# A change to a kernel

A Trainium2 kernel in Tile. Each change is traced through the code before it is run; then its result is given, and at the end why.

## The inputs

From the reference program:

~~~python
D_MODEL = 2048
BATCH = 1
SEQ = 512
DEPTH = 1
D_A = D_MODEL // 2
HEAD_SIZE = 64
N_HEADS_A = D_A // HEAD_SIZE
LORA_W = 64
LORA_A = 64
D_B = D_MODEL // 2
CONV_GROUPS = 16
CONV_WIDTH = 3
N_BRANCH = 2
RMS_EPS = 1e-6
GN_EPS = 64e-5
COLS_A = 3 * D_A + LORA_W + LORA_A
OFF_ZA = COLS_A
OFF_B = OFF_ZA + D_A
OFF_GATE = OFF_B + 4 * D_B
N_IN = OFF_GATE + N_BRANCH * D_MODEL
kernel_name = "hybrid_rwkv7_shortconv_gated_merge"
_drawn_inputs = setup_inputs
def setup_inputs(seed: int = 0) -> dict:
    key = jax.random.key(seed)
    ks = jax.random.split(key, 24)
    L, D = DEPTH, D_MODEL
    nrm = lambda k, s, sc: jax.random.normal(k, s, jnp.float32) * sc
    return {
        "x": nrm(ks[0], (BATCH, SEQ, D), 1.0),
        "c": nrm(ks[1], (BATCH, D), 1.0),
        "ada_w": nrm(ks[2], (L, D, 3 * D), 0.5 * D ** -0.5),
        "ada_b": nrm(ks[3], (L, 3 * D), 0.01),
        "pre_gain": 1.0 + nrm(ks[4], (L, D), 0.05),
        "post_gain": 1.0 + nrm(ks[5], (L, D), 0.05),
        "w_in": nrm(ks[6], (L, D, N_IN), D ** -0.5),
        "mu_shift": jax.random.uniform(ks[7], (L, COLS_A), jnp.float32),
        "w0": nrm(ks[8], (L, D_A), 1.0),
        "w2": nrm(ks[9], (L, LORA_W, D_A), 0.5 * LORA_W ** -0.5),
        "a0": nrm(ks[10], (L, D_A), 0.5),
        "a2": nrm(ks[11], (L, LORA_A, D_A), 0.5 * LORA_A ** -0.5),
        "k_k": 0.85 + nrm(ks[12], (L, D_A), 0.05),
        "k_a": 1.0 + nrm(ks[13], (L, D_A), 0.05),
        "r_k": nrm(ks[14], (L, N_HEADS_A, HEAD_SIZE), 0.1),
        "lnx_gain": 1.0 + nrm(ks[15], (L, D_A), 0.05),
        "lnx_bias": nrm(ks[16], (L, D_A), 0.01),
        "conv_w": nrm(ks[17], (L, CONV_WIDTH, D_B), CONV_WIDTH ** -0.5),
        "p_a": nrm(ks[18], (L, D_A, D), D_A ** -0.5),
        "p_b": nrm(ks[19], (L, D_B, D), D_B ** -0.5),
        "w_out": nrm(ks[20], (L, D, D), D ** -0.5),
    }
def setup_inputs(seed=0):
    import zlib
    import numpy as np
    out = dict(_drawn_inputs(seed))
    spreads = {}
    factors = {'ada_b': 4.421,
     'post_gain': 3.69,
     'w2': 3.985,
     'k_k': 36.959,
     'k_a': 4.656,
     'lnx_gain': 6.495,
     'lnx_bias': 51.062}
    for name, (base, spread) in spreads.items():
        noise = np.random.default_rng([zlib.crc32(name.encode()), seed]).standard_normal(out[name].shape)
        drawn = base * np.exp(spread * noise) if base else spread * noise
        out[name] = __import__('jax').numpy.asarray(drawn.astype(out[name].dtype))
    for name, factor in factors.items():
        out[name] = (out[name] * factor).astype(out[name].dtype)
    return out
~~~

## The kernel

This version passes the check below. Parts that the changes do not touch are left out, as marked.

~~~python
import math
from contextlib import ExitStack
import concourse.bass as bass
import concourse.tile as tile
from concourse import mybir
from concourse._compat import with_exitstack
F32 = mybir.dt.float32
F32R = mybir.dt.float32r
I32 = mybir.dt.int32
AF = mybir.ActivationFunctionType
ALU = mybir.AluOpType
PSUM = bass.MemoryType.PSUM
DRAM = bass.MemoryType.DRAM
P = 128
T = 512
D = 2048
KT = D // P
DA = 1024
NP = DA // P
NH = 2
HS = 64
C = 64
NC = T // C
HB = C // 2
RMS_EPS = 1e-6
GN_EPS = 64e-5
NQ = D // T
NG4 = 4
DECAY = math.exp(-0.5)
MAGIC = 0x5F3759DF
WAIT = dict(w=9.41, a=1.49, k=5.88, kk=8.64, g0=9.5, g=2.2, inv=80.0, p=2.0, y=2.0, t=1.3, z=1.3, u=2.0,
            s=4.4, n=25.0, b=12.0, b2=6.0)
STEP = 0.66
URGENT = 3000
T_R, T_K, T_V, T_LORA, T_ZA, T_BG, T_CG, T_HB, T_ZB, T_GA, T_GB = 0, 8, 16, 24, 25, 33, 41, 49, 57, 65, 81
NT_IN = 97
PRM = {}
# ... lines 38 to 42 left out
NPRM = _n
NY = 3
NYC = 10
NM = 42
NGB, NGA = 16, 14
BANKS = dict(mm=2, pg=2, pc=2, py=1, sm=1)
NR = 4
NTMP = 7
RAW = 4
GROUPS = ((0, 1, 0, 4), (0, 2, 4, 16), (1, 1, 0, 4), (2, 2, 0, 16), (4, 2, 0, 12), (6, 2, 0, 12), (4, 4, 12, 16),
          (8, 4, 0, 12), (12, 4, 0, 12))
NX = 3
NFULL = 2
KREST = 8
NXY = 0
FIRST = (T_R, T_K, T_V, T_LORA) + tuple(t + i for i in range(NX) for t in (T_CG, T_HB, T_BG, T_ZB))
NADA = 6
NOPEN = 3
NSEQ = 2
COST = dict(c=2.36, m=1.1, h=1.0, hi=0.68, lo=1.35, dve=0.72, pool=1.35, rate=380e3, lag=2.2, begin=25.0, late=3.6,
            ahead=0.7)
ALL = {getattr(mybir.EngineType, e) for e in ("PE", "DVE", "Activation", "Pool", "SP")}
@with_exitstack
def trunk(ctx: ExitStack, tc: tile.TileContext, xT_d, x_d, prm_d, crow_d, ada1_d, ada2_d, rows_d, w_d, lora_d, pa_d, pb_d,
          wo_d, out_d):
    nc = tc.nc
    V, A, G, TE, S = nc.vector, nc.scalar, nc.gpsimd, nc.tensor, nc.sync
    cst = ctx.enter_context(tc.tile_pool(name="cst", bufs=1))
    hp = ctx.enter_context(tc.tile_pool(name="hp", bufs=1))
    wp = ctx.enter_context(tc.tile_pool(name="wp", bufs=1))
    ev = ctx.enter_context(tc.tile_pool(name="ev", bufs=1))
    yp = ctx.enter_context(tc.tile_pool(name="yp", bufs=NY))
    dp = ctx.enter_context(tc.tile_pool(name="dp", bufs=2, space=DRAM))
    psp = {"mm": ctx.enter_context(tc.tile_pool(name="psp", bufs=1, space=PSUM))}
    psp["pg"] = psp["mm"]
    def bank(tag, name, n=T):
        return psp[tag].tile([P, T], F32, tag=tag, bufs=BANKS[tag], name=name)[:, 0:n]
    def yslot(name, dt=F32, pool=yp):
        return pool.tile([P, T], dt, tag="ys", name=name)
    prm = cst.tile([P, NPRM], F32, name="prm")
    A.dma_start(prm, prm_d)
    def pc(name, i, n=1):
        o = PRM[name] + i
        return prm[:, o:o + n]
    ident = cst.tile([P, P], F32, name="ident")
    G.memset(ident, 1.0)
    G.affine_select(ident, ident, [[-1, P]], ALU.is_equal, 0.0, base=0, channel_multiplier=1)
    ones = cst.tile([P, C], F32, name="ones")
    G.memset(ones, 1.0)
    hsum = ev.tile([P, T], F32, tag="cv", bufs=1, name="hsum")[:, 0:P]
# ... lines 93 to 95 left out
    hsumr = cst.tile([P, P], F32R, name="hsumr")
    V.tensor_copy(hsumr, hsum)
    gmask = cst.tile([P, P], F32, name="gmask")
    G.memset(gmask, 1.0)
    for r0 in (0, C):
# ... lines 101 to 103 left out
    twoid = cst.tile([P, C], F32, name="twoid")
    V.tensor_copy(twoid[0:C, :], ident[0:C, 0:C])
    V.tensor_copy(twoid[C:P, :], ident[C:P, C:P])
    omu = cst.tile([P, 25], F32, name="omu")
    V.tensor_scalar(omu, pc("mu", 0, 25), -1.0, 1.0, ALU.mult, ALU.add)
    hw0 = cst.tile([P, 16], F32, name="hw0")
    V.tensor_scalar(hw0, pc("w0", 0, 16), 0.5, None, ALU.mult)
    oka = cst.tile([P, 8], F32, name="oka")
    V.tensor_scalar(oka, pc("ka", 0, 8), -1.0, 1.0, ALU.mult, ALU.add)
    def hslot(name, dt=F32R):
        return hp.tile([P, T], dt, tag="h", bufs=2 * KT, name=name)
    hH, hL = [None] * KT, [None] * KT
    def rsqrt(y, s, u, it=3):
        V.tensor_scalar(y.bitcast(I32), s.bitcast(I32), 1, None, ALU.logical_shift_right)
        V.tensor_scalar(y.bitcast(I32), y.bitcast(I32), -1, MAGIC, ALU.mult, ALU.add)
        for _ in range(it):
            V.tensor_tensor(u, y, y, ALU.mult)
            V.scalar_tensor_tensor(u, u, -0.5, s, ALU.mult, ALU.mult)
            V.scalar_tensor_tensor(y, u, 1.5, y, ALU.add, ALU.mult)
    def split(H, L, src, eng=G):
        A.activation(H, src, AF.Copy)
        eng.tensor_tensor(L, src, H.bitcast(F32), ALU.subtract)
    def quarter(src, name):
        raw = wp.tile([P, 4, P], F32, tag="raw", bufs=RAW, name=f"raw_{name}")
        S.dma_start(raw, src)
        H = wp.tile([P, 4, P], F32R, tag="wH", bufs=4, name=f"wH_{name}")
        L = wp.tile([P, 4, P], F32R, tag="wL", bufs=4, name=f"wL_{name}")
        split(H, L, raw)
        return H, L
    def three(ps, wH, wL, xH, xL, start, stop):
        TE.matmul(ps, wH, xH, start=start, stop=False)
        TE.matmul(ps, wH, xL, start=False, stop=False)
        TE.matmul(ps, wL, xH, start=False, stop=stop)
    def product(ps, src, rH, rL, name):
        n = len(rH)
        for q in range(n // 4):
            H, L = quarter(src(q), f"{name}_{q}")
            for i in range(4):
                k = 4 * q + i
                three(ps, H[:, i, :], L[:, i, :], rH[k], rL[k], k == 0, k == n - 1)
    def drive(stream, sides):
        now = 0.0
        with tc.manual_schedule(engines={mybir.EngineType.PE}):
# ... lines 147 to 165 left out
    def evac_z(ps, name):
        th = ev.tile([P, T], F32, tag="th", bufs=1, name=f"th_{name}")
        A.activation(th, ps, AF.Tanh, scale=0.5)
        o = yslot(name)
        V.scalar_tensor_tensor(o, th, 1.0, ps, ALU.add, ALU.mult)
        return o
    cs = cst.tile([P, KT], F32, name="cs")
# ... lines 173 to 177 left out
    gp = mixers.enter_context(tc.tile_pool(name="gp", bufs=4))
    for i in range(1 + NX):
        g4 = gp.tile([P, 4, T], F32, tag="Gm", name=f"firsts{i}")
        first.update({t: g4[:, k, :] for k, t in enumerate(FIRST[4 * i:4 * i + 4])})
    yb_s = dp.tile([NP, P, T], F32, tag="yb", bufs=1, name="yb_s")
    hold = {}
    def use_cg(i, ps):
        cg = ev.tile([P, T], F32, tag="cv", bufs=1, name=f"cg{i}")
        A.activation(cg, ps, AF.Copy)
        hold["cg", i] = cg
    def use_hb(i, ps):
        u = ev.tile([P, T], F32, tag="u", bufs=1, name=f"u{i}")
        V.tensor_tensor(u, ps, hold.pop(("cg", i)), ALU.mult)
        v = ev.tile([P, T], F32, tag="cv", bufs=1, name=f"cv{i}")
        A.activation(v, u, AF.Copy, scale=pc("cw", 16 + i))
        V.scalar_tensor_tensor(v[:, 1:T], u[:, 0:T - 1], pc("cw", 8 + i), v[:, 1:T], ALU.mult, ALU.add)
        V.scalar_tensor_tensor(v[:, 2:T], u[:, 0:T - 2], pc("cw", i), v[:, 2:T], ALU.mult, ALU.add)
        hold["cv", i] = v
    def use_bg(i, ps):
        V.tensor_tensor(hold["cv", i], ps, hold["cv", i], ALU.mult)
    def use_zb(i, ps):
        yb = evac_z(ps, f"yb{i}")
        V.scalar_tensor_tensor(yb, hold.pop(("cv", i)), 0.5, yb, ALU.mult, ALU.mult)
        S.dma_start(yb_s[i], yb)
    USES = ((T_CG, use_cg), (T_HB, use_hb), (T_BG, use_bg), (T_ZB, use_zb))
    with tc.tile_pool(name="ap", bufs=1) as ap, tc.tile_pool(name="psa", bufs=1, space=PSUM) as psa:
# ... lines 204 to 206 left out
        crow = ap.tile([P, D], F32, tag="ada", bufs=NADA, name="crow")[0:1, :]
        A.dma_start(crow, crow_d)
        ada, accs = {}, {}
        def fetch(j, parts=(0, 1)):
            for i in parts:
                ada[j, i] = ap.tile([P, D], F32, tag="ada", bufs=NADA, name=f"ada{j}_{i}")
                S.dma_start(ada[j, i], ada1_d[j, i])
# ... lines 214 to 220 left out
        def load():
            k0, n, ts = blocks[len(raws)]
            raw = wp.tile([P, 4, P], F32, tag="raw", bufs=RAW, name=f"fraw{k0}_{ts[0]}")
            ts = sorted(ts)
            step = ts[1] - ts[0] if n < 4 else 1
            S.dma_start(raw.rearrange("p (i k) c -> p i k c", k=n),
                        w_d[ts[0]:ts[-1] + 1:step, k0 // 4, :, k0 % 4:k0 % 4 + n, :].rearrange("i p k c -> p i k c"))
            raws.append((raw, {t: n * i for i, t in enumerate(ts)}))
        def halve():
            k0, n, ts = blocks[len(loaded)]
            raw, at = raws[len(loaded)]
            H = wp.tile([P, 4, P], F32R, tag="wH", bufs=4, name=f"fH{k0}_{ts[0]}")
            L = wp.tile([P, 4, P], F32R, tag="wL", bufs=4, name=f"fL{k0}_{ts[0]}")
            split(H, L, raw)
            loaded.append((H, L, at))
        for _ in range(3):
            load()
        fetch(1)
        orow = ap.tile([P, P], F32, name="orow")[0:1, :]
        G.memset(orow, 1.0)
        ab1 = ap.tile([P, KT], F32, name="ab1")
        V.tensor_scalar(ab1, pc("ab", KT, KT), 1.0, None, ALU.add)
        V.tensor_tensor(ab1, ab1, pc("pre", 0, KT), ALU.mult)
        cth = ap.tile([P, D], F32, tag="ada", bufs=NADA, name="cth")[0:1, :]
        A.activation(cth, crow, AF.Tanh, scale=0.5)
        V.scalar_tensor_tensor(crow, cth, 1.0, crow, ALU.add, ALU.mult)
        csr = psa.tile([P, D], F32, name="csr")
        def columns(j, i):
            if i == 0:
                accs[j] = ap.tile([P, 2], F32, tag="acc", bufs=3, name=f"acc{j}")
            V.scalar_tensor_tensor(ada[j, i], ada[j, i], 0.5, csr, ALU.mult, ALU.mult, accum_out=accs[j][:, i:i + 1])
        xs, md = {}, {}
        def scales(j):
            md[j] = ap.tile([P, 2], F32, tag="md", bufs=3, name=f"md{j}")
            A.activation(md[j][:, 1:2], accs[j][:, 1:2], AF.Identity, bias=ab1[:, j:j + 1], scale=pc("pre", j))
            A.activation(md[j][:, 0:1], accs[j][:, 0:1], AF.Identity, bias=pc("ab", j))
        def modulate(j, rstd):
            xs[j] = ap.tile([P, T], F32, tag="t", bufs=3, name=f"xs{j}")
            V.scalar_tensor_tensor(xs[j], xT[j], md[j][:, 1:2], rstd, ALU.mult, ALU.mult)
            hH[j], hL[j] = hslot(f"hH{j}"), hslot(f"hL{j}")
            A.activation(hH[j], xs[j], AF.Identity, bias=md[j][:, 0:1])
        def lower(j):
            V.scalar_tensor_tensor(hL[j], xs.pop(j), md[j][:, 0:1], hH[j].bitcast(F32), ALU.add, ALU.subtract)
        pss = bank("mm", "pss")
        for k in range(KT):
            sq = ap.tile([P, T], F32, tag="t", bufs=3, name=f"sq{k}")
# ... lines 267 to 272 left out
        sums = ap.tile([P, T], F32, tag="t", bufs=3, name="sums")
# ... lines 274 to 278 left out
        ms = ap.tile([P, 3, 4], F32, name="ms")
        V.tensor_scalar(ms[:, 0], pst, 1.0 / (32 * D), RMS_EPS, ALU.mult, ALU.add)
        rsqrt(ms[:, 1], ms[:, 0], ms[:, 2])
        rsb = ap.tile([P, 4, P], F32, tag="t", bufs=3, name="rsb")
# ... lines 283 to 291 left out
        rstd = ap.tile([P, T], F32, name="rstd")
# ... lines 293 to 295 left out
        for _ in range(3):
# ... lines 297 to 302 left out
        ready, lands, cut = {0: now}, {1: now + 1.0, 2: now + 9.0, 3: now + 15.2}, {b: now + 0.4 * b for b in range(3)}
# ... lines 304 to 308 left out
        done, opened, units, at = 0, [], [], {}
# ... lines 310 to 312 left out
        def land(size):
            clk["dma"] = max(clk["dma"], now + COST["lag"]) + size / COST["rate"]
            return clk["dma"]
        def begins(e):
            w, j = e
            return max(clk["dve"], lands[j] if w[0] == "c" else at[e])
        def pump():
            while True:
# ... lines 321 to 329 left out
                elif prep and begins(prep[0]) <= now + COST["ahead"]:
                    w, j = prep.pop(0)
                    clk["dve"] = max(begins((w, j)), now - 0.3) + COST[w[0]]
                    if w == "m":
                        modulate(j, rstd)
                        clk["act"] = max(clk["act"], clk["dve"]) + COST["hi"]
                        at["h", j] = clk["act"]
                    elif w == "h":
                        lower(j)
                        ready[j] = clk["dve"] - 0.3
                    else:
                        columns(j, int(w[1]))
                        if w == "c1":
                            scales(j)
                            clk["act"] = max(clk["act"], clk["dve"]) + 0.4
                            at["m", j] = clk["act"]
                            if j + 3 < KT:
                                fetch(j + 3)
                                lands[j + 3] = land(2 * P * D * 4)
                else:
                    return
        def evict(t, k0, ps):
            if k0 == 0:
                A.activation(first[t], ps, AF.Copy)
                clk["act"] = max(clk["act"], now) + COST["hi"]
                return
            p = max(clk["pool"], max(clk["act"], now) + COST["hi"]) + COST["pool"]
            if p > now + COST["late"] or not prep:
                V.tensor_tensor(first[t], ps, first[t], ALU.add)
                clk["dve"] = max(clk["dve"], now) + COST["dve"]
            else:
                c = ap.tile([P, T], F32, tag="s", bufs=3, name=f"fs{k0}_{t}")
                A.activation(c, ps, AF.Copy)
                G.tensor_tensor(first[t], first[t], c, ALU.add)
                clk["act"] = max(clk["act"], now) + COST["hi"]
                clk["pool"] = p
        count = 0
        while units or opened:
            pump()
            u = next((u for u in opened if ready.get(u[3] + u[5], 1e9) <= now and u[3] + u[5] not in
                      [e[1] for e in prep if e[0] == "h"]), None)
            if u is None and units and len(opened) < NOPEN:
                b, t, k0, n = units[0]
                if cut.get(b, 1e9) <= now and k0 not in [e[1] for e in prep] and ready[k0] <= now:
                    units.pop(0)
                    u = [b, t, bank(("mm", "pg")[count % 2], f"fps{k0}_{t}"), k0, n, 0]
                    opened.append(u)
                    count += 1
            if u is None:
                now += 0.1
                continue
# ... lines 381 to 385 left out
            if u[5] == n:
                opened.remove(u)
                evict(t, k0, ps)
                left[b] -= 1
                while done < len(blocks) and left[done] == 0:
                    done += 1
        order.__exit__(None, None, None)
    psp["pc"] = psp["py"] = psp["sm"] = ctx.enter_context(tc.tile_pool(name="psq", bufs=1, space=PSUM))
    early = [("b", j, T_GB + j) for j in range(NGB)] + [("a", j, T_GA + j) for j in range(KT - NGA, KT)]
    gate_s = {e[:2]: k for k, e in enumerate(early)}
    th_s = dp.tile([len(early), P, T], F32, tag="th", bufs=1, name="th_s")
    ya_s = dp.tile([NP, P, T], F32, tag="ya", bufs=1, name="ya_s")
    with tc.tile_pool(name="rp", bufs=1) as rp:
        def tmp(name, dt=F32):
            return rp.tile([P, T], dt, tag="t", bufs=NTMP, name=name)
        def c3(t):
            return t.rearrange("p (c t) -> p c t", c=NC)
        def within(ps, w, H, L):
            TE.matmul(ps, w, H, start=True, stop=False)
            TE.matmul(ps, w, L, start=False, stop=True)
        def lerp(dst, ps, i):
            m = ev.tile([P, T], F32, tag="th", bufs=1, name=f"lm{i}")
            A.activation(m, ps, AF.Copy, scale=pc("mu", i))
            V.scalar_tensor_tensor(dst[:, 1:T], ps[:, 1:T], omu[:, i:i + 1], m[:, 0:T - 1], ALU.mult, ALU.add)
            V.tensor_scalar(dst[:, 0:1], ps[:, 0:1], omu[:, i:i + 1], None, ALU.mult)
        keep = rp.tile([P, NC // 4, C], F32, name="keep")
        G.memset(keep, 1.0)
# ... lines 413 to 419 left out
        laH = [rp.tile([P, T], F32R, name=f"laH{i}") for i in range(2)]
        laL = rp.tile([P, T], F32R, name="laL")
        wz = rp.tile([P, 2, P], F32R, name="wz")
        halves = (slice(0, HS), slice(HS, P))
        for i, b in enumerate(halves):
            A.activation(laH[i][b, :], la[b, :], AF.Copy)
            G.tensor_tensor(laL[b, :], la[b, :], laH[i][b, :].bitcast(F32), ALU.subtract)
            A.activation(wz[halves[1 - i], i], ident[halves[1 - i], :], AF.Copy, scale=0.0)
            A.activation(laH[i][halves[1 - i], :], twin[halves[1 - i], :], AF.Copy)
        def lowrank(ps, w, i):
            TE.matmul(ps, w, laH[i], start=True, stop=False)
            TE.matmul(ps, wz[:, i], laL, start=False, stop=True)
        def small(name):
            return bank("sm", f"ps_{name}")
        def prepare(j, got, out):
            n = f"_{j}"
            wa = rp.tile([P, 2, P], F32R, tag="wa", name="wa" + n)
            raw = tmp("raw" + n).rearrange("p (a b c) -> p a b c", a=2, b=2)
            S.dma_start(raw[:, 0], lora_d[j])
            for i, b in enumerate(halves):
                o = halves[1 - i]
                A.activation(wa[b, i], raw[b, 0, i], AF.Copy)
                A.activation(wz[b, i], raw[b, 0, i], AF.Copy)
                A.activation(raw[o, 1, i].bitcast(F32R), raw[o, 0, i], AF.Copy)
                G.tensor_tensor(wa[o, i], raw[o, 0, i], raw[o, 1, i], ALU.subtract)
            yield 0, WAIT["w"]
            psw = small("w" + n)
            lowrank(psw, wa[:, 0], 0)
            lw = tmp("lw" + n)
            A.activation(lw, psw, AF.Tanh, bias=hw0[:, j:j + 1], scale=0.5)
            V.tensor_scalar(lw, lw, -0.5 * DECAY, -0.5 * DECAY, ALU.mult, ALU.add)
            cum3 = c3(lw)
# ... lines 452 to 454 left out
            dec = rp.tile([P, NC, C + 1], F32, tag="dec", name="dec" + n)
            G.memset(dec[:, :, 0:1], 1.0)
            A.activation(dec[:, :, 1:C + 1], cum3, AF.Exp)
            A.activation(lw, lw, AF.Exp, scale=-1.0)
            end = rp.tile([P, NC], F32, tag="end", bufs=2, name="end" + n)
            A.activation(end.unsqueeze(2), dec[:, :, C:C + 1], AF.Copy)
            yield 0.5, WAIT["a"]
            psa = small("a" + n)
            lowrank(psa, wa[:, 1], 1)
            a = tmp("a" + n)
            A.activation(a, psa, AF.Tanh, bias=hw0[:, 8 + j:9 + j], scale=0.5)
            V.tensor_scalar(a, a, 0.5, 0.5, ALU.mult, ALU.add)
            while "k" not in got:
                yield 0, 0
            kr = got["k"]
            sq = tmp("sq" + n)
            A.activation(sq, kr, AF.Square, scale=pc("kk", j))
            sH, sL = tmp("sH" + n, F32R), tmp("sL" + n, F32R)
            split(sH, sL, sq)
            yield 0.5, WAIT["k"]
            psk = small("k" + n)
            within(psk, hsumr, sH, sL)
            V.tensor_scalar(sq, psk, 1e-24, None, ALU.max)
            kk = tmp("kk" + n)
            rsqrt(kk, sq, tmp("ku" + n))
            V.scalar_tensor_tensor(kk, kr, pc("kk", j), kk, ALU.mult, ALU.mult)
            u = tmp("u" + n)
            G.tensor_scalar(u, a, pc("ka", j), oka[:, j:j + 1], ALU.mult, ALU.add)
            V.tensor_tensor(kr, kr, u, ALU.mult)
            yield 0.5, WAIT["kk"]
            while "r" not in got or at["chain"] < j - 1:
                yield 0, 0
            rr, vv = got["r"], got["v"]
            AR = rp.tile([P, NC, P], F32, tag="AR", bufs=2, name="AR" + n)
            BK = blocks_of(j)
            V.tensor_tensor(a, kk, a, ALU.mult)
            for h, b in enumerate(halves):
                o = halves[1 - h]
                V.scalar_tensor_tensor(AR[b, :, b], c3(kk)[b], -1.0, dec[b, :, 0:C], ALU.mult, ALU.mult)
                V.tensor_tensor(BK[b, :, 0, b], c3(a)[b], cum3[b], ALU.mult)
                V.tensor_tensor(AR[b, :, o], c3(rr)[b], dec[b, :, 1:C + 1], ALU.mult)
                V.tensor_tensor(BK[b, :, 1, b], c3(kr)[b], cum3[b], ALU.mult)
            V.scalar_tensor_tensor(kr, rr, pc("rk", j), kr, ALU.mult, ALU.mult)
            bHL = tmp("bH" + n, F32R), tmp("bL" + n, F32R)
            out.update(AR=AR, end=end, vpad=got["vpad"])
            at["ops"] = j + 1
            yield 0, WAIT["b"]
            split(*bHL, kr)
            yield 0, WAIT["b2"]
            psb = small("b" + n)
            within(psb, hsumr, *bHL)
            bon = rp.tile([P, T], F32, tag="bon", bufs=2, name="bon" + n)
# ... lines 507 to 509 left out
        BKs = [rp.tile([P, NC, 2, P], F32, name="BK0"), gp.tile([P, NC, 2, P], F32, tag="Gm", name="BK1")]
        GG = rp.tile([P, 2, NC, P], F32, name="GG0")
        XB = rp.tile([P, NC, P], F32, name="XB")
        SB = rp.tile([P, 2, P], F32, name="SB")
        UB = rp.tile([P, P], F32, name="UB")
# ... lines 515 to 517 left out
        def room_of(name, zero=False):
            if name not in rooms:
                rooms[name] = gp.tile([P, 2, NC, P], F32, tag="Gm", name=name)
                if zero:
                    G.memset(rooms[name], 0.0)
            return rooms[name][:, 0], rooms[name][:, 1]
        def blocks_of(j):
            if j == 1:
                G.memset(BKs[1], 0.0)
            return BKs[j % 2]
        def invert(j, AR, out, **_):
            n = f"_{j}"
            yield 0, WAIT["g0"]
            GB, GK = room_of("GG") if j % 2 else (GG[:, 0], GG[:, 1])
            BK = BKs[j % 2]
            for c0 in (0, 4):
                for i, g in enumerate((GB, GK)):
                    pg = four("pg", f"pg{n}_{c0}_{i}")
                    for k in range(4):
                        TE.matmul(pg[:, k, :], BK[:, c0 + k, i, :], AR[:, c0 + k, :], start=True, stop=True)
                    V.tensor_tensor(g[:, c0:c0 + 4, :], pg, gmask.unsqueeze(1).to_broadcast([P, 4, P]), ALU.mult)
                    yield 0.9, WAIT["g"]
            NB = NH * NC * 2
            s1 = dp.tile([NH * NC, 2, HB, HB], F32, tag="s1", name="s1" + n)
# ... lines 542 to 545 left out
            M = rp.tile([P, NC * P], F32, tag="M", name="M" + n)
            wide = lambda r: M[r:r + NB].rearrange("p (a b) -> p a b", a=HB)
            part = lambda i, h: M[blk[h][1], i * NC * HB:(i + 1) * NC * HB].rearrange("p (c t) -> p c t", c=NC)
            X, XT = wide(0), wide(C)
            TT = M.rearrange("p (a b) -> p a b", a=HB)
            for g in range(NG4):
                S.dma_start(TT[g * NB:(g + 1) * NB], s1.rearrange("q b s t -> (q b) s t"))
            Xg = rp.tile([P, HB, HB // NG4], F32, tag="Xg", name="Xg" + n)
# ... lines 554 to 556 left out
            for s in range(HB - 1):
                m, u = HB - 1 - s, s // NG4 + 1
                w = rp.tile([P, 76], F32, tag="invt", name=f"invt{n}_{s}")[:, 0:m * u].rearrange(
                    "p (t j) -> p t j", t=m)
                V.tensor_tensor(w, TT[:, s, s + 1:HB].unsqueeze(2).to_broadcast([P, m, u]),
                                Xg[:, s, 0:u].unsqueeze(1).to_broadcast([P, m, u]), ALU.mult)
                V.tensor_tensor(Xg[:, s + 1:HB, 0:u], Xg[:, s + 1:HB, 0:u], w, ALU.add)
            for g in range(NG4):
# ... lines 565 to 567 left out
            s2 = dp.tile([NH * NC, 2, HB, HB], F32, tag="s2", name="s2" + n)
            S.dma_start(s2.rearrange("q b t j -> (q b) t j"), X)
            s3 = dp.tile([NH * NC, 2, HB, HB], F32, tag="s3", name="s3" + n)
# ... lines 571 to 576 left out
            def lower(name, left, right):
                ps = [bank("pg", f"{name}{h}{n}", NC * HB).rearrange("p (c t) -> p c t", c=NC) for h in range(NH)]
                for c in range(NC):
                    for h in range(NH):
                        l, r = left(h, c), right(h, c)
                        row = h * C + (HB if name == "py" else 0)
                        TE.matmul(ps[h][blk[h][1], c, :], l, r, start=True, stop=True,
                                  tile_position=(row, h * C + HB))
                return ps
            ps = lower("pw", lambda h, c: GB[blk[h][0], c, blk[h][1]], lambda h, c: XB[blk[h][0], c, blk[h][0]])
            for h in range(NH):
                A.activation(part(0, h), ps[h][blk[h][1]], AF.Copy)
            yield 0.6, WAIT["p"]
            ps = lower("py", lambda h, c: part(1, h)[:, c, :], lambda h, c: part(0, h)[:, c, :])
            for h in range(NH):
                A.activation(XB[blk[h][1], :, blk[h][0]], ps[h][blk[h][1]], AF.Copy)
            out.update(GB=GB, GK=GK)
            yield 0.6, WAIT["y"]
        def four(tag, name):
            return bank(tag, name).rearrange("p (a b) -> p a b", a=4)
        def chunks(j, AR, GB, GK, bon, end, vpad, za, **_):
            n = f"_{j}"
            VB, YB = room_of("VY", True)
            Z, Kt = room_of("ZK")
            BK = BKs[j % 2]
            for c0 in (0, 4):
                cs4 = slice(c0, c0 + 4)
                for i in range(2):
                    pt = four("pg", f"pt{n}_{c0}_{i}")
                    for k in range(4):
                        TE.transpose(pt[:, k, :], BK[:, c0 + k, i, :], ident)
                    if i:
                        A.activation(Kt[:, cs4, :], pt, AF.Copy)
                    else:
                        for b in halves:
                            A.activation(GB[b, cs4, b], pt[b, :, b], AF.Copy)
                yield 0.9, WAIT["t"]
            for c0, m in ((0, 4), (4, 4), (8, 1)):
                pv = four("pg", f"pv{n}_{c0}")
                for k in range(m):
                    TE.transpose(pv[:, k, :], vpad[:, (c0 + k) * C:(c0 + k + 2) * C], ident)
                for h, b in enumerate(halves):
                    k0, k1 = max(c0 + h - 1, 0), min(c0 + m + h - 1, NC)
                    if k0 < k1:
                        w0 = k0 + 1 - h - c0
                        A.activation(VB[b, k0:k1, b], pv[b, w0:w0 + k1 - k0, b], AF.Copy)
                yield 0.12 * m, WAIT["t"]
            at["turned"] = j + 1
            turned.add(j)
            for c0 in (0, 4):
                pz = four("pg", f"pz{n}_{c0}")
                for k in range(4):
                    TE.matmul(pz[:, k, :], XB[:, c0 + k, :], GB[:, c0 + k, :], start=True, stop=True)
                A.activation(Z[:, c0:c0 + 4, :], pz, AF.Copy)
                yield 0.9, WAIT["z"]
            yt = tmp("yt" + n).rearrange("p (c v) -> p c v", c=NC)
            for c in range(NC):
                if c % 4 == 0:
                    p1, p2 = four("pc", f"p1{n}_{c}"), four("py", f"p2{n}_{c}")
                o1, o2 = p1[:, c % 4, :], p2[:, c % 4, :]
                S0, S1 = SB[:, c % 2, :], SB[:, (c + 1) % 2, :]
# ... lines 638 to 640 left out
                for b in halves:
                    A.activation(UB[b, b], o1[b, b], AF.Copy)
                if c < NC - 1:
                    TE.matmul(o2, Kt[:, c, :], VB[:, c, :], start=True, stop=False)
# ... lines 645 to 648 left out
                if c < NC - 1:
                    for b in halves:
                        A.activation(S1[b, b], o2[b, b], AF.Copy, scale=end[b, c:c + 1])
                if c % 4 == 3:
                    for h in range(NH):
                        b, o = halves[h], halves[1 - h]
                        A.activation(yt[o, c - 3:c + 1, :], p1[o, :, b], AF.Copy)
                        V.tensor_tensor(yt[o, c - 3:c + 1, :], p2[o, :, b], yt[o, c - 3:c + 1, :], ALU.add)
                yield 0.22, WAIT["s"]
            at["chain"] = j + 1
            st = rp.tile([P, 4, NC], F32, tag="st", name="st" + n)
            m, s, rs, ru = (st[:, i, :] for i in range(4))
            V.tensor_reduce(m, yt, mybir.AxisListType.X, ALU.add)
            V.tensor_scalar(m, m, 1.0 / HS, None, ALU.mult)
            V.tensor_tensor(yt, yt, m.unsqueeze(2).to_broadcast([P, NC, C]), ALU.subtract)
            sq = tmp("ysq" + n).rearrange("p (c v) -> p c v", c=NC)
            A.activation(sq, yt, AF.Square)
            V.tensor_reduce(s, sq, mybir.AxisListType.X, ALU.add)
            V.tensor_scalar(s, s, 1.0 / HS, GN_EPS, ALU.mult, ALU.add)
            rsqrt(rs, s, ru)
            for h in range(NH):
                b, o = halves[h], halves[1 - h]
                V.tensor_tensor(YB[o, :, b], yt[o], rs[o].unsqueeze(2).to_broadcast([C, NC, C]), ALU.mult)
            yield 0.0, WAIT["n"]
            yps = bank("pc", "y" + n)
            for c in range(NC):
                TE.matmul(yps[:, c * C:(c + 1) * C], YB[:, c, :], twoid, start=True, stop=True)
            y = tmp("y" + n)
            A.activation(y, yps, AF.Identity, bias=pc("lb", j), scale=pc("lg", j))
            G.tensor_tensor(y, y, bon, ALU.add)
            yield 1.8, 0.0
# ... lines 680 to 685 left out
        def col(t, name, use, k0=0):
            ps = bank("mm", f"ps_{name}")
            for q in range(k0 // 4, KT // 4):
                H, L = quarter(w_d[t, q], f"{name}_{q}")
                for i in range(4):
                    k = 4 * q + i
                    three(ps, H[:, i, :], L[:, i, :], hH[k], hL[k], k == k0, k == KT - 1)
                    if k < KT - 1:
                        yield
            with tc.high_priority(offset=URGENT // 2):
                use(ps)
            yield
        za, rkv, ops = {}, [dict() for _ in range(NP)], [dict() for _ in range(NP)]
        def use_rkv(j, t, ps):
            if t // NP == 2:
                pad = rp.tile([P, T + 2 * C], F32, tag="v", bufs=2, name=f"v{t}")
                d = pad[:, C:C + T]
            else:
                d = rp.tile([P, T], F32, tag="rk", bufs=2, name=f"rk{t}")
            lerp(d, ps, t)
            if t // NP == 2:
                G.memset(pad[:, 0:C], 0.0)
                G.memset(pad[:, C + T:], 0.0)
                rkv[j]["vpad"] = pad
            rkv[j]["rkv"[t // NP]] = d
        def use_conv(i, t, f, ps):
            if i < NX:
                V.tensor_tensor(first[t], ps, first[t], ALU.add)
                ps = first[t]
            f(i, ps)
            if i < NX and f is use_zb:
                at["extra"] += 1
        def use_za(j, ps):
            za[j] = evac_z(ps, f"za{j}")
        def use_gate(k, ps):
            th = yslot(f"th{k}")
            A.activation(th, ps, AF.Tanh, scale=0.5)
            S.dma_start(th_s[k], th)
        for t in (T_K, T_V, T_R):
            use_rkv(0, t, first[t])
# ... lines 726 to 729 left out
        convs = [(t + i, f, i) for i in range(NFULL, NP) for t, f in USES]
        gates = list(range(NP))
        waiting = list(early)
        turned, begun = set(), {0}
        at = {"ops": 0, "inv": 0, "chunks": 0, "extra": 0, "turned": 0, "chain": 0}
        def room(j):
            return at["ops"] >= j and (j < NR - 2 or j - (NR - 2) in turned)
        def main():
            while triples or convs or gates or waiting:
                if triples and at["extra"] == NX - NFULL and (triples[0][1] != T_K or room(triples[0][0])):
                    j, t = triples.pop(0)
                    begun.add(j)
                    yield from col(t + j, f"c{t + j}", lambda ps: use_rkv(j, t + j, ps))
                elif gates and gates[0] <= at["chunks"] + (0 if convs else 1):
                    j = gates.pop(0)
                    yield from col(T_ZA + j, f"c{T_ZA + j}", lambda ps: use_za(j, ps))
                elif convs:
                    t, f, i = convs.pop(0)
                    yield from col(t, f"c{t}", lambda ps: use_conv(i, t, f, ps), KREST if i < NX else 0)
                elif waiting:
                    b, j, t = waiting.pop(0)
                    yield from col(t, f"c{t}", lambda ps: use_gate(gate_s[b, j], ps))
                else:
                    yield True
        def side(name, behind, make):
            for j in range(NP):
                while not behind(j):
                    yield 0, 0
                yield from make(j)
                at[name] = j + 1
        drive(main(), [
            [side("chunks", lambda j: at["inv"] > j and "bon" in ops[j], lambda j: chunks(j, za=za, **ops[j])),
             0.0, URGENT],
            [side("inv", lambda j: at["ops"] > j,
                  lambda j: invert(j, out=ops[j], **ops[j])), 0.0, 0],
            [side("ops", lambda j: j in begun, lambda j: prepare(j, rkv[j], ops[j])), 0.0, 0]])
    mixers.close()
    with tc.tile_pool(name="mp", bufs=1) as mp, tc.tile_pool(name="yc", bufs=NYC) as yc:
        def mslot(name, dt=F32):
            return mp.tile([P, T], dt, tag="ms", bufs=NM, name=name)
        def tanh_gate(j, tg, name, slot):
            ps1 = bank("mm", f"pg_{name}{j}")
            product(ps1, lambda q: w_d[tg + j, q], hH, hL, f"g{name}{j}")
            th = slot(f"th_{name}{j}")
            A.activation(th, ps1, AF.Tanh, scale=0.5)
            return th
        def gated(j, tg, p_d, yH, yL, name):
            if (name, j) in held:
                th = held.pop((name, j))
            elif (name, j) in gate_s:
                th = ev.tile([P, T], F32, tag=("th", "cv")[j % 2], bufs=1, name=f"th_{name}{j}")
                S.dma_start(th, th_s[gate_s[name, j]])
            else:
                th = tanh_gate(j, tg, name, lambda nm: ev.tile([P, T], F32, tag="th", bufs=1, name=nm))
            ps2 = bank("pg", f"py_{name}{j}")
            product(ps2, lambda q: p_d[j, q], yH, yL, f"p{name}{j}")
            return th, ps2
        held = {("a", 0): tanh_gate(0, T_GA, "a", mslot)}
        bHL = [(mslot(f"bH{i}", F32R), mslot(f"bL{i}", F32R)) for i in range(NP)]
        for i in range(NP):
            yb = yslot(f"yb{i}", pool=yc)
            S.dma_start(yb, yb_s[i])
            split(*bHL[i], yb, V)
        bH, bL = zip(*bHL)
        gg = [mslot(f"gg{n}") for n in range(NQ)]
        onesr = mp.tile([P, P], F32R, name="onesr")
        for i in range(2):
            V.tensor_copy(onesr[:, i * C:(i + 1) * C], ones)
        rows, gates, gsum = {}, {}, {}
        def gate_load(e):
            rows[e] = mslot(f"gr{e}")
            S.dma_start(rows[e], ada2_d[e % KT, :, e // KT * T:(e // KT + 1) * T])
        def gate_add(e):
            n, kk = e // KT, e % KT
            if kk:
                V.scalar_tensor_tensor(gsum[n], rows.pop(e), cs[:, kk:kk + 1], gsum[n], ALU.mult, ALU.add)
            else:
                gsum[n] = bank(("pc", "pc", "py", "mm")[n], f"gsum{n}")
                V.tensor_scalar(gsum[n], rows.pop(e), cs[:, 0:1], None, ALU.mult)
        def gate_split(n):
            gates[n] = mslot(f"gH{n}", F32R), mslot(f"gL{n}", F32R), mslot(f"row{n}_0"), mslot(f"row{n}_1")
            for i in range(2):
                S.dma_start(gates[n][2 + i], rows_d[i:i + 1, n * T:(n + 1) * T].to_broadcast([P, T]))
            split(gates[n][0], gates[n][1], gsum.pop(n), V)
        def gate_row(n):
            pg = bank("sm" if n < NQ - 1 else "pg", f"pgate{n}")
            gH, gL, r0, r1 = gates.pop(n)
            TE.matmul(pg, onesr, gH, start=True, stop=False)
            TE.matmul(pg, onesr, gL, start=False, stop=True)
            V.tensor_tensor(gg[n], pg, r0, ALU.add)
            V.tensor_tensor(gg[n], gg[n], r1, ALU.mult)
        def gate_step(i):
            for e in (2 * i - 2, 2 * i - 1):
                if 0 <= e < NQ * KT:
                    gate_add(e)
            for e in (2 * i, 2 * i + 1):
                if e < NQ * KT:
                    gate_load(e)
            if i % 8 == 2 and i > 8:
                gate_split(i // 8 - 1)
            if i % 8 == 4 and i > 8:
                gate_row(i // 8 - 1)
        mr = [None] * KT
        for j in range(KT):
            th, ps2 = gated(j, T_GB, pb_d, bH, bL, "b")
            mr[j] = mslot(f"m{j}")
            V.scalar_tensor_tensor(mr[j], th, 1.0, ps2, ALU.add, ALU.mult)
            gate_step(j)
        aH, aL = [], []
        for i in range(NP):
            if i < NP - 1:
                ya = ev.tile([P, T], F32, tag=("cv", "u")[i % 2], bufs=1, name=f"ya{i}")
                S.dma_start(ya, ya_s[i])
            else:
                ya = za[i]
            H = yslot(f"aH{i}", F32R, yc)
            L = yslot(f"aL{i}", F32R) if i < NY - 1 else mslot(f"aL{i}", F32R)
            split(H, L, ya, V)
            aH.append(H)
            aL.append(L)
        mH, mL = [None] * KT, [None] * KT
        for i, j in enumerate((1, 0) + tuple(range(2, KT))):
            th, ps2 = gated(j, T_GA, pa_d, aH, aL, "a")
            V.scalar_tensor_tensor(th, th, 1.0, ps2, ALU.add, ALU.mult)
            m = ev.tile([P, T], F32, tag="u", bufs=1, name=f"mm{j}")
            G.tensor_tensor(m, th, mr[j], ALU.add)
            H, L = mslot(f"mH{j}", F32R), mslot(f"mL{j}", F32R)
            A.activation(H, m, AF.Copy, scale=0.5)
            V.scalar_tensor_tensor(L, m, 0.5, H.bitcast(F32), ALU.mult, ALU.subtract)
            mH[j], mL[j] = H, L
            gate_step(KT + i)
        o = [[None] * NQ for _ in range(4)]
        ssq = cst.tile([P, 4, NQ], F32, name="ssq")
        def wo(n, k, last):
            raw = mslot(f"wo{n}_{k}") if last else wp.tile([P, T], F32, tag="raw", bufs=RAW, name=f"wo{n}_{k}")
            S.dma_start(raw, wo_d[k, :, n * T:(n + 1) * T])
            if last:
                H, L = hslot(f"oH{k}"), hslot(f"oL{k}")
            else:
                H = wp.tile([P, T], F32R, tag="wH", bufs=4, name=f"oH{n}_{k}")
                L = wp.tile([P, T], F32R, tag="wL", bufs=4, name=f"oL{n}_{k}")
            split(H, L, raw, V if last else G)
            return H, L
        def osum(i, n, ps):
            sq = ev.tile([P, T], F32, tag="th", bufs=1, name=f"osq{i}_{n}")
            A.activation(sq, ps, AF.Square, accum_out=ssq[:, i, n:n + 1])
        def omm(ps, i, k, W):
            m0 = slice(i * P, (i + 1) * P)
            three(ps, mH[k][:, m0], mL[k][:, m0], W[0], W[1], k == 0, k == KT - 1)
        for n in range(NQ - 1):
            tags = ("pc", "pc", "py", "sm") if n % 2 == 0 else ("mm", "mm", "pg", "pg")
            pso = [bank(tags[i], f"po{n}_{i}") for i in range(4)]
            for k in range(KT):
                W = wo(n, k, False)
                for i in range(4):
                    omm(pso[i], i, k, W)
                if n == 0 and k < 5:
                    gate_step(2 * KT + k)
            for i in range(4):
                o[i][n] = yslot(f"o{i}_{n}", pool=yc if n < 2 else yp)
                osum(i, n, pso[i])
                V.tensor_tensor(o[i][n], pso[i], gg[n], ALU.mult)
        Ws = [wo(NQ - 1, k, True) for k in range(KT)]
        for i in range(4):
            rs = cst.tile([P, 4], F32, tag="rs", bufs=2, name=f"ors{i}")
            V.tensor_reduce(rs[:, 0:1], ssq[:, i, 0:NQ - 1], mybir.AxisListType.X, ALU.add)
            V.tensor_scalar(rs[:, 0:1], rs[:, 0:1], D * RMS_EPS, None, ALU.add)
            xr = [mslot(f"xr{i}_{n}") for n in range(NQ)]
            for n in range(NQ):
                S.dma_start(xr[n], x_d[i * P:(i + 1) * P, n * T:(n + 1) * T])
            ps = bank(("mm", "pg")[i % 2], f"pl{i}")
            for k in range(KT):
                omm(ps, i, k, Ws[k])
            osum(i, NQ - 1, ps)
            og = ev.tile([P, T], F32, tag=("u", "cv")[i % 2], bufs=1, name=f"ol{i}")
            V.tensor_tensor(og, ps, gg[NQ - 1], ALU.mult)
            V.tensor_scalar(rs[:, 1:2], ssq[:, i, NQ - 1:NQ], rs[:, 0:1], 1.0 / D, ALU.add, ALU.mult)
            rsqrt(rs[:, 2:3], rs[:, 1:2], rs[:, 3:4])
            A.activation(o[i][0], o[i][0], AF.Copy, scale=rs[:, 2:3])
            G.tensor_tensor(xr[0], o[i][0], xr[0], ALU.add)
            o[i][NQ - 1] = og
            for n in (1, 2, 3, 0):
                if n:
                    V.scalar_tensor_tensor(xr[n], o[i][n], rs[:, 2:3], xr[n], ALU.mult, ALU.add)
                S.dma_start(out_d[i * P:(i + 1) * P, n * T:(n + 1) * T], xr[n])
_INS = ["xT", "x", "prm", "crow", "ada1", "ada2", "rows", "w", "lora", "pa", "pb", "wo"]
def _lay(x, c, ada_w, ada_b, pre_gain, post_gain, w_in, mu_shift, w0, w2, a0, a2, k_k, k_a, r_k, lnx_gain, lnx_bias,
         conv_w, p_a, p_b, w_out):
    import numpy as np
    def cols(v):
        return np.asarray(v).reshape(-1, P).T
    def quarters(w):
        w = np.asarray(w)
        k, n = w.shape
        return w.reshape(k // T, 4, P, n // P, P).transpose(3, 0, 2, 1, 4)
    ada = np.asarray(ada_w)[0]
    ab = np.asarray(ada_b)[0]
    return {
# ... lines 928 to 936 left out
        "lora": np.stack([np.tile(np.asarray(v)[0], (2, 1)).reshape(P, NP, P) for v in (w2, a2)], axis=2).transpose(
# ... lines 938 to 942 left out
def kernel(**inputs):
    import numpy as _np
    import concourse.bacc as _bacc
    import concourse.tile as _tile
    from concourse import mybir as _mybir
    from concourse.bass_utils import run_bass_kernel_spmd as _run
    laid = _lay(**inputs)
    nc = _bacc.Bacc("TRN2", target_bir_lowering=False, num_devices=1)
    arrays, args = {}, []
    for name in _INS:
        a = _np.ascontiguousarray(laid[name])
        arrays[f"in_{name}_dram"] = a
        args.append(nc.dram_tensor(f"in_{name}_dram", a.shape, _mybir.dt.from_np(a.dtype), kind="ExternalInput").ap())
    args.append(nc.dram_tensor("out_0_dram", (T, D), _mybir.dt.float32, kind="ExternalOutput").ap())
    with _tile.TileContext(nc) as tc:
        trunk(tc, *args)
    r = _run(nc, [arrays], core_ids=[0])
    return r.results[0]["out_0_dram"].reshape(1, T, D)
~~~

## The check

Each version is built for the chip and then run in the instruction-level simulator with its race detector on. The run must end, and the outputs must be finite and agree with the reference within bounds. A version can fail by a data race, a semaphore race, a deadlock, NaN or inf, wrong values, a read of memory that it has not written, or a refusal by the build. The simulator fills memory that was never written with NaN and refuses most reads of bytes that still belong to an earlier tile. Tile gives a tile its slot at its first write; tiles of one tag take their slots in the order in which the code first writes them, while other ready work may be reordered; a deadlock over slots is found when the kernel is built.

## Change 1, to the kernel above

~~~diff
--- before.py
+++ after.py
@@ -791,7 +791,7 @@
             S.dma_start(yb, yb_s[i])
             split(*bHL[i], yb, V)
         bH, bL = zip(*bHL)
-        gg = [mslot(f"gg{n}") for n in range(NQ)]
+        gg = [None] * NQ
         onesr = mp.tile([P, P], F32R, name="onesr")
         for i in range(2):
             V.tensor_copy(onesr[:, i * C:(i + 1) * C], ones)
@@ -814,21 +814,24 @@
         def gate_row(n):
             pg = bank("sm" if n < NQ - 1 else "pg", f"pgate{n}")
             gH, gL, r0, r1 = gates.pop(n)
+            gg[n] = mslot(f"gg{n}")
             TE.matmul(pg, onesr, gH, start=True, stop=False)
             TE.matmul(pg, onesr, gL, start=False, stop=True)
             V.tensor_tensor(gg[n], pg, r0, ALU.add)
             V.tensor_tensor(gg[n], gg[n], r1, ALU.mult)
         def gate_step(i):
-            for e in (2 * i - 2, 2 * i - 1):
-                if 0 <= e < NQ * KT:
-                    gate_add(e)
             for e in (2 * i, 2 * i + 1):
                 if e < NQ * KT:
                     gate_load(e)
-            if i % 8 == 2 and i > 8:
+            if i % 8 == 5 and i > 8:
+                gate_row(i // 8 - 1)
+            for e in (2 * i - 4, 2 * i - 3):
+                if 0 <= e < NQ * KT:
+                    gate_add(e)
+            if i % 8 == 3 and i > 8:
                 gate_split(i // 8 - 1)
-            if i % 8 == 4 and i > 8:
-                gate_row(i // 8 - 1)
+        inline = tc.manual_schedule(engines={mybir.EngineType.DVE})
+        inline.__enter__()
         mr = [None] * KT
         for j in range(KT):
             th, ps2 = gated(j, T_GB, pb_d, bH, bL, "b")
@@ -847,17 +850,21 @@
             split(H, L, ya, V)
             aH.append(H)
             aL.append(L)
-        mH, mL = [None] * KT, [None] * KT
+        mH, mL, mm = [None] * KT, [None] * KT, {}
+        def low(j):
+            V.scalar_tensor_tensor(mL[j], mm.pop(j), 0.5, mH[j].bitcast(F32), ALU.mult, ALU.subtract)
         for i, j in enumerate((1, 0) + tuple(range(2, KT))):
             th, ps2 = gated(j, T_GA, pa_d, aH, aL, "a")
             V.scalar_tensor_tensor(th, th, 1.0, ps2, ALU.add, ALU.mult)
-            m = ev.tile([P, T], F32, tag="u", bufs=1, name=f"mm{j}")
-            G.tensor_tensor(m, th, mr[j], ALU.add)
-            H, L = mslot(f"mH{j}", F32R), mslot(f"mL{j}", F32R)
-            A.activation(H, m, AF.Copy, scale=0.5)
-            V.scalar_tensor_tensor(L, m, 0.5, H.bitcast(F32), ALU.mult, ALU.subtract)
-            mH[j], mL[j] = H, L
+            for b in list(mm):
+                low(b)
+            mm[j] = ev.tile([P, T], F32, tag="u", bufs=1, name=f"mm{j}")
+            G.tensor_tensor(mm[j], th, mr[j], ALU.add)
+            mH[j], mL[j] = mslot(f"mH{j}", F32R), mslot(f"mL{j}", F32R)
+            A.activation(mH[j], mm[j], AF.Copy, scale=0.5)
             gate_step(KT + i)
+        low(j)
+        inline.__exit__(None, None, None)
         o = [[None] * NQ for _ in range(4)]
         ssq = cst.tile([P, 4, NQ], F32, name="ssq")
         def wo(n, k, last):
@@ -883,7 +890,7 @@
                 W = wo(n, k, False)
                 for i in range(4):
                     omm(pso[i], i, k, W)
-                if n == 0 and k < 5:
+                if n == 0 and k < 6:
                     gate_step(2 * KT + k)
             for i in range(4):
                 o[i][n] = yslot(f"o{i}_{n}", pool=yc if n < 2 else yp)
~~~

### Trace

1. The diff, hunk by hunk.
 - `gg = [None] * NQ` replaces four `mslot` calls. `gate_row` now makes `gg[n]` (tag "ms", `NM = 42`).
 - `gate_step`: loads come first. `gate_row` moves from `i % 8 == 4` to 5, and adds now take `2*i-4, 2*i-3` (two steps after the load, formerly one). `gate_split` moves from 2 to 3.
 - `tc.manual_schedule(engines={DVE})` is opened before the B loop and closed after the A loop.
 - A loop: the `mL` write becomes `low(b)`, run one trip later. `mm` is a dict, and the "u" tag keeps `bufs=1`.
 - `k < 5` becomes `k < 6`.

2. Is every row added before its split, and does every step exist? Group n needs e up to 16n+15, which is added at i = 8n+9: 9, 17, 25, 33. Splits fall at 11, 19, 27, 35 and rows at 13, 21, 29, 37. The last call is `gate_step(2 * KT + 5)` = 37, so `k < 6` reaches `gate_row(3)`. `gg[3]` is first read after the n loop and `gg[0]` after trip n=0, so values and names hold.

3. PSUM banks: could a gsum meet another tile? `gsum[0]` (pc) lives over steps 2–11 and `gsum[1]` (pc) over 10–19, in two buffers. `gsum[2]` (py) lives over 18–27. `gsum[3]` (mm) lives over 26–35, after the only other use of "mm" in the B and A loops (`tanh_gate` for j=1, step 16). `pgate3` takes "pg" at step 37, before `po1_2` and `po1_3`. Within one tile, Tile orders two engines' accesses per bank. This closes.

4. The "u" tag: `ya1`, `ya3`, `ya5` precede `mm`. In trip i, `low(b)` reads `mm` of trip i-1 before the G add writes the new `mm`. With one buffer, the new G add therefore waits for the previous `low`. On its own that is an order, not a cycle: `low` needs only `mH` and an `mL` slot. After the last trip `low(j)` uses j = 15, the right index.

5. Slots of "ms". Which tiles of this tag are live, and can 42 hold them?
 - `th_a0`, until A trip 1.
 - `bH`/`bL`, 16, until the end of the B loop.
 - `mr`, 16, one released per A trip by the G add.
 - `aL` for i = 2..7, six tiles, until the last A product.
 - `mH`, one per A trip, and `mL`, one per A trip, both kept for the output product.
 - rows `gr`, the four tiles of a split (`gH`, `gL`, `r0`, `r1`), and `gg`.
 A tile takes its slot at its first write, and the tag's first writes go in code order. Moving the `gg` tile call therefore changes no slot.

6. Version before, as calibration. The tight place is step 28 (A trip 12): mr 3, mH 13, mL 13, aL 6, gg 2 = 37; rows 56 and 57 make 39; `r0`, `r1` make 41. `gH` and `gL` can already be released, because their two matmuls need no "ms" slot. `gg[2]` is the 42nd. The count agrees with `NM = 42`, with nothing spare. Rows awaiting an add could be drained early there, as an add writes only `gsum`, and DVE was free to take it when ready.

7. New version, B loop. Step 11: mr 12, bH/bL 16, held 1; after adds 18 and 19, rows 20..23; four split tiles: 37. Step 13: mr 14, 16, 1, rows 22..27 (6), `r0`, `r1`, then `gg[0]`: 40, or 42 if `gH` and `gL` are still held. It fits.

8. New version, A loop, early trip. Step 19 (i=3): mr 12, mH 4, mL 3, aL 6, gg 1, four rows, four split tiles = 34. Fits.

9. Middle trip, step 26 (i=10): mr 5, mH 11, mL 10, aL 6, gg 2 = 34. After adds 48 and 49, rows 50..53 remain: 38. Fits.

10. Step 27 (i=11). After the G add mr is 4. `mH` is written 12 times and `mL` 11 times (`low` for trips 0..10). aL 6, gg 2. Sum 35.
 - Loads 54 and 55 are issued. The step's adds are 2·27−4 = 50 and 51, and they free those rows. Rows 52, 53, 54, 55 remain: 39.
 - 27 % 8 == 3, so `gate_split(2)` runs: `S.dma_start(gates[n][2 + i], ...)` takes two slots, 41. `A.activation(H, src, AF.Copy)` takes `gH`, 42.
 - `eng.tensor_tensor(L, src, H.bitcast(F32), ALU.subtract)` on V is the first write of `gL`: the 43rd.

11. Can any of the 42 be released before that subtract?
 - Rows 52 and 53 are freed by `gate_add` in step 28. Both are DVE instructions written after this subtract, and the manual schedule holds DVE to written order. Rows 54 and 55 come later still.
 - `gH` is read by the subtract itself. `r0` and `r1` are read by `gate_row(2)` at step 29, also on DVE.
 - The next `mr` is released by trip 12's G add. That needs `th` from trip 12's `V.scalar_tensor_tensor(th, ...)`, behind the subtract on DVE, and also the "u" slot, held until `low` of trip 11, behind it too.
 - `aL` is read by the products of trips 12..15. Those need the "pg" banks drained by the same DVE instructions, so they cannot all finish.
 - `mH`, `mL`, `gg[0]` and `gg[1]` are read only after the A loop.
 None can go first: the DVE subtract waits for a slot that only later DVE instructions free.

12. Does the old freedom cover it? With DVE reordered, adds 52 and 53 could run first and leave 41 slots used. The new `inline` scope removes that freedom, while the two-step lag keeps two more rows alive. Both parts are in this diff.

13. Even past step 27, step 28 would hold mr 3, mH 13, mL 12, aL 6, gg 2, rows 54..57, `r0`, `r1` = 42. `low` of trip 12 would then ask for a 43rd. The same shortage returns.

14. Remaining places: new operands are the same kinds as before (DVE with one PSUM input, G on SBUF only). Left out in part: `drive` and `prepare`; they do not touch "ms".

15. Weighing: values, banks and indices hold. The slot cycle at `gate_split(2)` does not depend on timing, only on DVE's written order. The forecast is a deadlock over "ms" slots found while building; the doubt is how strictly the manual schedule binds DVE.

Verdict before the run: it deadlocks (chance of passing: 9 in 100).

### Result

The version deadlocked.

~~~text
DeadlockException: Deadlock detected!
Tile th_a14_13393 (needed by I-13394, InstDMACopy from kernel.py::781) is waiting for a slot of tag 'th' of pool 'ev' (bufs=1); all of that tag's slots are held by th_a12_13283.
Tile gL2_13276 (needed by I-13282, InstTensorTensor from kernel.py::125) is waiting for a slot of tag 'ms' of pool 'mp' (bufs=42); all of that tag's slots are held by aL2_12534, aL3_12540, aL4_12546, aL5_12552, aL6_12558, aL7_12562, gH2_13275, gg0_12418, gg1_12955, gr52_13216, gr53_13218, gr54_13269, gr55_13271, m12_12364, m13_12411, m14_12464, m15_12511, mH0_12730, mH10_13213, mH11_13266, mH1_12680, mH2_12782, mH3_12835, mH4_12895, mH5_12947, mH6_13005, mH7_13057, mH8_13109, mH9_13161, mL0_12731, mL10_13214, mL1_12681, mL2_12783, mL3_12836, mL4_12896, mL5_12948, mL6_13006, mL7_13058, mL8_1311 [cut]
Tile th_a15_13445 (needed by I-13446, InstDMACopy from kernel.py::781) is waiting for a slot of tag 'cv' of pool 'ev' (bufs=1); all of that tag's slots are held by th_a13_13335.
Tile py_a14_13395 (needed by I-13402, InstMatmult from kernel.py::134) is waiting for a slot of tag 'pg' of pool 'psp' (bufs=2); all of that tag's slots are held by py_a12_13285, py_a13_13337.
Tile oH0_0_13506 (needed by I-13508, InstActivation from kernel.py::124) is waiting for a slot of tag 'wH' of pool 'wp' (bufs=4); all of that tag's slots are held by wH_pa14_0_13398, wH_pa14_1_13416, wH_pa15_0_13450, wH_pa15_1_13468.
Tile wo0_4_13588 (needed by I-13589, InstDMACopy from kernel.py::872) is waiting for a slot of tag 'raw' of pool 'wp' (bufs=4); all of that tag's slots are held by wo0_0_13504, wo0_1_13524, wo0_2_13544, wo0_3_13562.
If the tiles on a line above must be live at the same time, raise bufs= for their tag or give some of them another tag.
  line 964, in kernel: with _tile.TileContext(nc) as tc:
~~~

## Trying a fix

Steps 10 and 11 found it: gL2, first written by the subtract in `split` (kernel.py::125), lacks a slot among 42. The cut "ms" line shows gr52 to gr55. Pool `yc` has 10 slots and only eight aH there: it can take `r0` and `r1`, keeping lag and order.

~~~diff
--- before.py
+++ after.py
@@ -808,5 +808,6 @@
                 V.tensor_scalar(gsum[n], rows.pop(e), cs[:, 0:1], None, ALU.mult)
         def gate_split(n):
-            gates[n] = mslot(f"gH{n}", F32R), mslot(f"gL{n}", F32R), mslot(f"row{n}_0"), mslot(f"row{n}_1")
+            r0, r1 = yslot(f"row{n}_0", pool=yc), yslot(f"row{n}_1", pool=yc)
+            gates[n] = mslot(f"gH{n}", F32R), mslot(f"gL{n}", F32R), r0, r1
             for i in range(2):
                 S.dma_start(gates[n][2 + i], rows_d[i:i + 1, n * T:(n + 1) * T].to_broadcast([P, T]))
~~~

At the subtract, "ms" now holds 41; mL11 brings 42. Adds 52 and 53 then free rows. From trip 13's first DVE write both "pg" banks can serve the last two products, so the six aL can leave before `low` of trip 12. In `yc`, eight aH plus two rows make 10, and row3 plus eight o tiles also make 10. The doubt is a cycle hidden further on, since that release relies on PE running ahead. Chance of passing: 83 in 100.

The patched version passed the check.

The run confirms that moving `r0` and `r1` breaks the slot cycle in the build, and that nothing hidden further on stops this check; the patched version was not run on a chip. The patch cures the fault and keeps the two-step lag and the coded DVE order. It gives up the two spare `yc` slots of the A loop. A pass does not show that all six `aL` leave before `low` of trip 12, as forecast. By the count, at least two must be gone when `gg[2]` is first written, or "ms" would hold 44.

## Why change 1 failed

A tile keeps its slot until its last access, read or write, has finished. An engine held to coded order must therefore never wait for a slot that only its own later instructions can free. Here `tc.manual_schedule(engines={mybir.EngineType.DVE})` fixes that order, and `2 * i - 4, 2 * i - 3` lengthens the life of the rows. Before the change, DVE was free to run a ready add first, and each row was due one step after its load.

On a chip. The build stops while the instructions are being ordered, so no program exists and nothing reaches a chip.

The trace in hindsight. The verdict was right, and steps 10 and 11 decided it. One reason in step 11 is false: `mH` is not read only after the A loop, since `low(b)` reads `mH[j]` one trip later inside it. Nor are `gg[0]` and `gg[1]`, which their own `gate_row` already reads. The last readers of all three do stand after the loop, so their slots stay held as counted. Step 2 is loose: outside its own `gate_row`, `gg[0]` is first read at the end of trip n=0, after its k loop.

The doubt in step 15, how strictly the manual schedule binds DVE, is settled for this place: the rows of the next two adds were still held, so those adds were not moved ahead.

Step 13's sum of 42 is right, but the same shortage does not follow. `low` of trip 12 is coded in trip 13, behind that trip's first DVE write. By then both "pg" banks can be drained, the last products can run, and the six `aL` can be released. No run reached that place with the failing layout. In the patched version the sum is 40, as `r0` and `r1` are in `yc`.

Step 14's remark on `drive` and `prepare` touched left-out lines, but the verdict did not rest on it.

To carry over. When a change fixes an engine's order or lengthens the life of a tile, count the tag's live tiles at each first write. Where no slot is free, check that one can be released without an instruction that must come after that write, for example by the fixed order, by its data, by the order of a tag's first writes or by another slot it waits for.
